# A change to a kernel

A Trainium2 kernel in raw Bass. Each change is traced through the code before it is run; then its result is given, and at the end why.

## The inputs

From the reference program:

~~~python
D_MODEL = 1024
BATCH = 1
SEQ = 256
DEPTH = 2
ATTN_HEADS = 8
ATTN_KV_HEADS = 2
ATTN_HEAD_DIM = D_MODEL // ATTN_HEADS
ATTN_WIDTH = ATTN_HEADS * ATTN_HEAD_DIM
ATTN_KV_WIDTH = ATTN_KV_HEADS * ATTN_HEAD_DIM
ATTN_ROT_DIM = ATTN_HEAD_DIM // 4
IDX_HEADS = 8
IDX_DIM = 64
IDX_ROT_DIM = IDX_DIM // 4
INDEX_TOPK = 256
Q_BLOCK = 128
ROPE_THETA = 500000.0
GDN_HEADS = 8
GDN_DK = 128
GDN_DV = 128
GDN_QK_WIDTH = GDN_HEADS * GDN_DK
GDN_WIDTH = GDN_HEADS * GDN_DV
GDN_QKV_WIDTH = 2 * GDN_QK_WIDTH + GDN_WIDTH
CONV_K = 4
CHUNK = 64
N_BRANCH = 2
NORM_EPS = 1e-6
IN_SPLITS = [
    ATTN_WIDTH,
    ATTN_KV_WIDTH,
    ATTN_KV_WIDTH,
    ATTN_WIDTH,
    IDX_HEADS * IDX_DIM,
    IDX_DIM,
    IDX_HEADS,
    GDN_QKV_WIDTH,
    GDN_WIDTH,
    GDN_HEADS,
    GDN_HEADS,
    N_BRANCH * D_MODEL,
]
IN_COLS = sum(IN_SPLITS)
IN_SPLIT_IDX = [sum(IN_SPLITS[:i + 1]) for i in range(len(IN_SPLITS) - 1)]
N_MIXERS = 4
HEADS_PER_GROUP = 4
NSA_HEADS = HEADS_PER_GROUP
def setup_inputs(seed=0):
    out = dict(first_inputs(seed))
    for name, value in second_inputs(seed + 1).items():
        if name != "x":
            out[name + "_2"] = value
    return out
def setup_inputs(seed=0):
    import zlib
    import numpy as np
    out = dict(_drawn_inputs(seed))
    spreads = {}
    factors = {'gdn_norm_gain': 2.714,
     'nsa_qk_gain_2': 4.113,
     'diff_qk_gain_2': 3.167,
     'gla_norm_2': 3.37,
     'hgrn_norm_2': 3.337,
     'ple_norm_2': 38.636,
     'diff_lambda_2': 4.219,
     'diff_norm_2': 5.619,
     'norm_ffn_2': 3.002}
    for name, (base, spread) in spreads.items():
        noise = np.random.default_rng([zlib.crc32(name.encode()), seed]).standard_normal(out[name].shape)
        drawn = base * np.exp(spread * noise) if base else spread * noise
        out[name] = __import__('jax').numpy.asarray(drawn.astype(out[name].dtype))
    for name, factor in factors.items():
        out[name] = (out[name] * factor).astype(out[name].dtype)
    return out
~~~

## The kernel

This version passes the check below. Parts that the changes do not touch are left out, as marked.

~~~python
import math
from contextlib import ExitStack
import numpy as np
import concourse.bass as bass
from concourse import mybir
P = 128
S = 256
T = S // P
D = 1024
KD = D // P
DEPTH = 2
F32 = mybir.dt.float32
# ... lines 13 to 26 left out
W_P1B = GATE0 - ZB0
HD = 64
(NQ0, KC0, KS0, VS0, KW0, VW0, NG0, DQ0, DK0, DV0, GQ0, GK0, GV0, GLR0, GOG0, RQ0, RF0, RI0, ROG0, COLS2) = (
    0, 256, 384, 448, 512, 576, 640, 652, 908, 1164, 1420, 1548, 1676, 1932, 1948, 2204, 2460, 2716, 2972, 3228)
NCMP, CMP_L, CMP_S = 15, 32, 16
FF = 3584
NE = 8
PLE = 256
LEVELS = 7
RING = 7
# ... lines 37 to 46 stand in the diff
    ctx = ExitStack()
    with ctx:
        sems = {}
        def sem(name):
            if name not in sems:
                sems[name] = ctx.enter_context(nc.semaphore(name))
            return sems[name]
        CHAINS = {
            "cmp_by_tensor": ("cmp_hT", "cmp_kv", "cmp_kT", "cmp_scores", "cmp_pT", "cmp_out"),
            "cmp_by_scalar": ("cmp_silu", "cmp_ksq", "cmp_kroot", "cmp_kT_out", "cmp_scaled", "cmp_exp", "cmp_pT_out"),
# ... lines 57 to 64 left out
        CHAINED = {name: (chain, i, len(names)) for chain, names in CHAINS.items() for i, name in enumerate(names)}
# ... lines 66 to 74 left out
        x_t = sb("x", T * D)
        X = x_t[:, :].rearrange("p (t d) -> p t d", t=T)
        ht_t = sb("hT", KD * S)
        HT = ht_t[:, :].rearrange("p (k s) -> p k s", k=KD)
        xn_t = sb("xn", T * D)
        XN = xn_t[:, :].rearrange("p (t d) -> p t d", t=T)
        mix_t = sb("mix", T * D)
        MIX = mix_t[:, :].rearrange("p (t d) -> p t d", t=T)
        ring = sb("ring", RING * HALF)
        ident_t = sb("ident", P)
        IDENT = ident_t[:, :]
# ... lines 86 to 109 left out
        GAINC = cols_t[:, 0:64]
        TAPS = cols_t[:, 64:256].rearrange("p (l k c) -> p l k c", l=DEPTH, k=CONV)
        rows_t = sb("param_rows", 2440)
        at = [0]
        def rows(n):
            at[0] += n
            return rows_t[:, at[0] - n:at[0]]
        R_GDN = rows(DEPTH * DK)
        R_KI = rows(DEPTH * IDX_D)
        R_DT = rows(DEPTH * GH)
        R_EA = rows(DEPTH * GH)
        R_NSA = rows(DEPTH * 4 * HD)
        R_DQK = rows(DEPTH * 2 * 32)
        R_LAM = rows(DEPTH * 4 * 32)
        R_DN = rows(DEPTH * HD)
        R_GLAN = rows(DEPTH * HD)
        R_HGN = rows(DEPTH * HD)
        CMPPOS = rows(DEPTH * CMP_L)
        GLAB = rows(DEPTH)
# ... lines 129 to 143 left out
        w2_t = sb("cmp_w2", DEPTH * 2 * 2 * HD)
        W2 = w2_t[:, :].rearrange("p (l j k n) -> p l j k n", l=DEPTH, j=2, k=2)
        router_t = sb("router", KD * NE)
        ROUTER = router_t[:, :].rearrange("p (k e) -> p k e", k=KD)
        AREA = 22720
        area = sb("area", AREA)
        def view(a, n):
            assert a + n <= AREA
            return area[:, a:a + n]
        psum = ctx.enter_context(nc.psum_tensor("psum", [P, 8, 512], F32))
        PS = psum[:, :, :]
# ... lines 155 to 171 left out
        WOVEN = ("p1", "zb", "gate")
        TILES, LOADS = [], []
        def half_view(n, shape):
            k, w = shape
            r = slot_of(n)
            return ring[:, r * HALF:r * HALF + k * w].rearrange("p (k w) -> p k w", k=k)
        def kview(w):
            return w.rearrange("(k p) n -> p k n", p=P)
        def tile(group, w, c0, n, evac, nk=KD):
            per = nk if nk * n <= HALF else nk // 2
            first = len(LOADS)
            for k in range(0, nk, per):
                LOADS.append(((per, n), [(None, kview(w)[:, k:k + per, c0:c0 + n])]))
            bank = 0 if group[0] in WOVEN else 2 * (len(TILES) % 2)
            TILES.append(dict(group=group, n=n, c0=c0, evac=evac, first=first, halves=nk // per, per=per, nk=nk,
                              end=len(LOADS), bank=bank))
        def span(group, w, c0, c1, evac, nk=KD):
# ... lines 189 to 192 left out
        for L in range(DEPTH):
            w = A["w_in"][L]
# ... lines 195 to 198 left out
            span(("gate", L), w, GATE0, COLS1, "act")
            span(("out", L), A["w_out"][L], 0, D, "dve")
        for L in range(DEPTH):
            span(("u", L), A["w_in_2"][L], 0, COLS2, "act")
            CMPW[L] = len(LOADS)
            for q in range(4):
                src = A["nsa_cmp_w1_2"][L].rearrange("j (l d) n -> j d l n", d=HD)
                LOADS.append(((8, 256), [(j, src[j, :, 8 * q:8 * q + 8, :]) for j in range(2)]))
            span(("out2", L), A["w_out_2"][L], 0, D, "dve")
            if L % 2 == 0:
                for c in range(0, FF, 512):
                    tile(("ffn", L), A["ffn_w_gate_2"][0], c, 512, "act")
                    tile(("ffn", L), A["ffn_w_up_2"][0], c, 512, "dve")
                DOWN[L] = len(LOADS)
                for k in range(0, FF // P, 2):
                    LOADS.append(((2, D), [(None, kview(A["ffn_w_down_2"][0])[:, k:k + 2, :])]))
            else:
                MOE0 = len(LOADS)
                MOE1 = MOE0 + NE * PER_EXPERT
                for _ in range(NE * PER_EXPERT):
                    LOADS.append(None)
            span(("pg", L), A["ple_w_gate_2"][L], 0, D, "act")
            span(("pp", L), A["ple_w_proj_2"][L], 0, D, "dve", PLE // P)
        def slot_of(n):
            return (n - MOE1 if n >= MOE1 else n - MOE0) % RING
        LANDED, counts = [], [0] * RING
        for n, load in enumerate(LOADS):
# ... lines 226 to 240 stand in the diff
            kind = TILES[g]["evac"]
            return "gemm_out_" + kind, sum(1 for d in TILES[:g + 1] if d["evac"] == kind)
        def acc(g):
            return PS[:, TILES[g]["bank"]:TILES[g]["bank"] + 2, :]
        def landed(eng, n):
            eng.wait_ge(sem(f"landed{slot_of(n)}"), LANDED[n])
        def used(n):
            return n + 1
        def gemm_begin(pe, g):
# ... lines 250 to 253 left out
        def gemm_steps(pe, gs, lhs, whole=None):
            for g in gs:
                d = TILES[g]
                gemm_begin(pe, g)
                for h in range(d["halves"]):
# ... lines 259 to 262 left out
                    w = half_view(n, (d["per"], d["n"]))
                    for k in range(d["per"]):
                        kk = h * d["per"] + k
# ... lines 266 to 268 left out
                        if (k + 1) % max(1, d["per"] // 4) == 0:
                            if k == d["per"] - 1:
                                last.then_inc(sem("weights_used"), 1)
# ... lines 272 to 275 left out
        def weave(main, other, n_main, n_other):
            done = 0
            for i in range(n_main):
                next(main)
                while (done + 1) * n_main <= (i + 1) * n_other:
                    next(other)
                    done += 1
            assert next(main, "end") == "end" and next(other, "end") == "end"
        def weave_tensor(main, other, n_main, n_other):
            done = 0
            for i in range(n_main):
                due = 4 * (i + 1) * n_other // n_main
                open_end = 4 * (i * n_other // n_main + 1)
                while next(main) == "gap":
# ... lines 290 to 292 left out
                while done < due:
                    next(other)
                    done += 1
            assert next(main, "end") == "end" and next(other, "end") == "end"
        def ht_lhs(k, t):
            return HT[:, k, t * P:(t + 1) * P]
        def transposes(blocks, bank0):
            for b, block in enumerate(blocks):
                for t in range(T):
                    src = block(t)
                    m = src.shape[1]
                    last = nc.tensor.transpose(PS[0:m, bank0 + b // 2, (b % 2) * S + t * P:(b % 2) * S + (t + 1) * P],
                                               src, IDENT)
            return last
        def bc(ap, shape):
            return ap.to_broadcast(shape)
# ... lines 309 to 318 left out
        def norm_dve(s, n, gain):
            s.eng.wait_ge(sem("norm_sums"), n + 1)
            s.after(nc.vector.tensor_scalar(MSQ, SS, 1.0 / D, EPS, ALU.mult, ALU.add).then_inc(sem("norm_means"), 1), "norm_means")
# ... lines 322 to 329 left out
            if gain is not None:
                for half in range(2):
                    s.eng.wait_ge(sem("norm_transposed"), told.get("ht_ready", 0) + 1)
                    ks = slice(4 * half, 4 * half + 4)
# ... lines 334 to 341 left out
        U = view(0, T * (QKV0)).rearrange("p (t c) -> p t c", t=T)
# ... lines 343 to 345 left out
        def proj1_pe(pe, L):
# ... lines 347 to 359 left out
            for i, g in enumerate(group("qkv", L)):
# ... lines 361 to 364 left out
                for j in range(4):
                    for k in range(KD):
# ... lines 367 to 373 left out
                        if j == 3 and k % 4 == 3:
                            last.then_inc(sem("weights_used"), 1)
# ... lines 376 to 381 left out
        def proj1_act(s, L):
# ... lines 383 to 394 left out
            for j, g in enumerate(group("qkv", L)):
                s.eng.wait_ge(sem("weights_used"), used(TILES[g]["end"] - 1))
                src = acc(g).rearrange("p b (j s) -> p (b j) s", j=2)
                s.after(nc.scalar.activation(XC[:, 4 * j:4 * j + 4, 3:3 + S], src, ACT.Copy).then_inc(sem("gemm_out_act"), 1), "gemm_out_act")
# ... lines 399 to 412 left out
            for g in group("ba", L):
                s.eng.wait_ge(sem("weights_used"), used(TILES[g]["end"] - 1))
# ... lines 415 to 418 left out
        SG = [xn_t[:, 1024 * i:1024 * i + 1024].rearrange("p (t c) -> p t c", t=T) for i in range(2)]
        def woven_act(s, names, L):
            for name in names:
                for i, g in enumerate(group(name, L)):
# ... lines 423 to 425 left out
                    s.eng.wait_ge(sem("weights_used"), used(d["end"] - 1))
                    a, b = d["c0"], d["c0"] + d["n"]
                    if name == "p1":
                        parts = [(U[:, :, max(a, lo):min(b, hi)], max(a, lo), min(b, hi), f) for lo, hi, f in
                                 ((0, Z0, ACT.Copy), (Z0, QI0, ACT.Silu), (QI0, QKV0, ACT.Copy))
                                 if max(a, lo) < min(b, hi)]
                    elif name == "zb":
                        parts = [(P1B[:, :, a - ZB0:b - ZB0], a, b, ACT.Silu)]
                    else:
                        if i >= 2:
                            s.eng.wait_ge(sem("gated"), 4 * L + i - 1)
                        parts = [(SG[i % 2], a, b, ACT.Sigmoid)]
                    for dst, lo, hi, f in parts[:-1]:
                        s.do(nc.scalar.activation(dst, acc(g)[:, :, lo - a:hi - a], f))
                    dst, lo, hi, f = parts[-1]
# ... lines 441 to 808 left out
        def attn_pe(pe, n, t, maps, values, outs):
# ... lines 810 to 823 left out
            per = 512 // w
# ... lines 825 to 906 left out
        def rope(s, v, half, f0, tmp):
# ... lines 908 to 912 left out
            for t in range(T):
                at, bt, ct, st, u, w = a[:, t], b[:, t], cos[:, t], sin[:, t], t1[:, t], t2[:, t]
# ... lines 915 to 1031 left out
        def mix_pe(pe, name, L, k):
            blocks = [(lambda t, j=j: MIX[:, t, j * P:(j + 1) * P]) for j in range(KD)]
            pe.wait_ge(sem("mix_ready"), 2 * k + 1)
            transposes(blocks[0:4], 4).then_inc(sem("mix_transposed"), 1)
            pe.wait_ge(sem("mix_ready"), 2 * k + 2)
# ... lines 1037 to 1040 left out
        def mix_act(s, k):
            for half in range(2):
                s.eng.wait_ge(sem("mix_transposed"), 2 * k + half + 1)
# ... lines 1044 to 1046 left out
        def residual_dve(s, name, L):
            gs = group(name, L)
            for i, g in enumerate(gs):
                d = TILES[g]
                s.eng.wait_ge(sem("weights_used"), used(d["end"] - 1))
# ... lines 1052 to 1054 left out
        def gate_dve(s):
            for half in range(2):
                c = slice(512 * half, 512 * half + 512)
                s.after(nc.vector.tensor_tensor(MIX[:, :, c], MIX[:, :, c], OA[:, :, c], ALU.add)
                        .then_inc(sem("mix_ready"), 1), "mix_ready")
# ... lines 1060 to 1084 left out
        def u_act(s, L):
            for g in group("u", L):
                d = TILES[g]
                s.eng.wait_ge(sem("weights_used"), used(d["end"] - 1))
# ... lines 1089 to 1119 left out
        def mixers_pe(pe, L, n0):
            yield
            pe.wait_ge(signal("cmp_x"), reached("cmp_x", L + 1))
            for q in range(4):
# ... lines 1124 to 1129 left out
                last.then_inc(sem("weights_used"), 1)
# ... lines 1131 to 1147 left out
            nc.tensor.transpose(PS[:, 6, 0:P], KCD.rearrange("p r d -> p (r d)"), IDENT).then_inc(signal("cmp_kT"), 1)
# ... lines 1149 to 1196 left out
        def mixers_act(s, L, n0):
            yield
            yield
            s.eng.wait_ge(sem("weights_used"), used(CMPW[L] + 3))
            s.after(nc.scalar.activation(HSB[0:32, :], PS[0:32, 4, 0:256], ACT.Silu).then_inc(signal("cmp_silu"), 1), "cmp_silu")
# ... lines 1202 to 1242 left out
        def prep_dve(s, L):
# ... lines 1244 to 1254 left out
            for i, (c, g) in enumerate(((KS0, 6), (KW0, 8))):
                src = bc(U2[:, :, c:c + HD].unsqueeze(2), [P, T, 2, HD])
# ... lines 1257 to 1388 left out
        def gla_pe(pe, L):
# ... lines 1390 to 1394 left out
            def out(u):
# ... lines 1396 to 1400 left out
                dst = PS[:, 3, (4 * t + h) * HD:(4 * t + h + 1) * HD]
# ... lines 1402 to 1522 left out
        def post_dve(s, L):
# ... lines 1524 to 1528 left out
            for t in range(T):
# ... lines 1530 to 1535 left out
                else:
                    s.after(ins.then_inc(sem("mix_ready"), 1), "mix_ready")
            s.do(nc.vector.tensor_tensor(MIX[:, :, 512:768], MIX[:, :, 512:768], U2[:, :, GOG0:GOG0 + 256], ALU.mult))
            s.after(nc.vector.tensor_tensor(MIX[:, :, 768:D], MIX[:, :, 768:D], U2[:, :, ROG0:ROG0 + 256], ALU.mult).then_inc(sem("mix_ready"), 1), "mix_ready")
# ... lines 1540 to 1542 left out
        def ffn_pe(pe, L):
            gs = group("ffn", L)
            def turn(f):
                pe.wait_ge(sem("gemm_out_dve"), evacuated(gs[2 * f + 1])[1])
                if f >= 2:
                    pe.wait_ge(sem("ffn_HT"), f - 1)
                transposes([(lambda t, j=j: HTOK[f % 2][:, t, j * P:(j + 1) * P]) for j in range(4)], 4 + 2 * (f % 2))\
                    .then_inc(sem("ffn_T"), 1)
            for f in range(7):
                gemm(pe, gs[2 * f], ht_lhs)
                gemm(pe, gs[2 * f + 1], ht_lhs)
                if f:
                    turn(f - 1)
            turn(6)
            pe.wait_ge(sem("ffn_HT"), 7)
            for i in range(14):
                n = DOWN[L] + i
                landed(pe, n)
                w = half_view(n, (2, D))
# ... lines 1562 to 1567 left out
                last.then_inc(sem("weights_used"), 1)
        def ffn_act(s, L):
# ... lines 1570 to 1575 left out
            for f in range(7):
                s.eng.wait_ge(sem("weights_used"), used(TILES[gs[2 * f]]["end"] - 1))
                if f >= 2:
                    s.eng.wait_ge(sem("gemm_out_dve"), evacuated(gs[2 * f - 3])[1])
                s.after(nc.scalar.activation(SGF[f % 2], acc(gs[2 * f]), ACT.Silu).then_inc(sem("gemm_out_act"), 1), "gemm_out_act")
# ... lines 1581 to 1584 left out
        def ffn_dve(s, L):
            gs = group("ffn", L)
            for f in range(7):
                g = gs[2 * f + 1]
                s.eng.wait_ge(sem("weights_used"), used(TILES[g]["end"] - 1))
# ... lines 1590 to 1593 left out
            s.eng.wait_ge(sem("weights_used"), used(DOWN[L] + 13))
# ... lines 1595 to 1597 left out
        SGP = view(12464, T * D).rearrange("p (t c) -> p t c", t=T)
        TMP = view(14512, T * 512).rearrange("p (t c) -> p t c", t=T)
        def ple_pe(pe, L, whole):
            pe.wait_ge(sem("ple_loaded"), 16 * (L + 1))
            transposes([(lambda t, j=j: PP[:, t, j * P:(j + 1) * P]) for j in range(2)], 4).then_inc(sem("ple_T"), 1)
            for i, g in enumerate(group("pg", L)):
# ... lines 1604 to 1607 left out
        def ple_act(s, L):
            s.eng.wait_ge(sem("ple_T"), L + 1)
            s.after(nc.scalar.activation(PPT, PS[:, 4, :].rearrange("p (k s) -> p k s", k=2), ACT.Copy).then_inc(sem("ple_pT"), 1), "ple_pT")
            for g in group("pg", L):
                d = TILES[g]
                s.eng.wait_ge(sem("weights_used"), used(d["end"] - 1))
                s.after(nc.scalar.activation(SGP[:, :, d["c0"]:d["c0"] + 512], acc(g), ACT.Sigmoid).then_inc(sem("gemm_out_act"), 1), "gemm_out_act")
        def ple_dve(s, L):
            s.eng.wait_ge(sem("gemm_out_act"), evacuated(group("pg", L)[-1])[1])
            for g in group("pp", L):
                d = TILES[g]
                c = slice(d["c0"], d["c0"] + 512)
                s.eng.wait_ge(sem("weights_used"), used(d["end"] - 1))
                s.after(nc.vector.tensor_tensor(TMP, SGP[:, :, c], acc(g), ALU.mult).then_inc(sem("gemm_out_dve"), 1), "gemm_out_dve")
                s.do(nc.vector.tensor_tensor(X[:, :, c], X[:, :, c], TMP, ALU.add))
            s.after(nc.vector.tensor_copy(SS[:, 0:1], SS[:, 0:1]).then_inc(sem("x_updated"), 1), "x_updated")
        PALL = view(0, T * (NE + 1) * CAP).rearrange("p (t e s) -> p t e s", t=T, e=NE + 1)
        WSEL = view(1728, T * NE * CAP).rearrange("p (t e s) -> p t e s", t=T, e=NE)
        PWT = view(3264, NE * S).rearrange("p (e s) -> p e s", e=NE)
# ... lines 1627 to 1637 stand in the diff
        MASK, EXPL, COMB, SLOT = [view(ROUTE + 96 + 16 * i, 16).rearrange("p (t e) -> p t e", t=T) for i in range(4)]
# ... lines 1639 to 1680 stand in the diff
            for t in range(T):
                for k in range(KD):
                    last = nc.tensor.matmul(PS[:, 4, t * NE:(t + 1) * NE], ht_lhs(k, t), ROUTER[:, k, :],
                                            start=k == 0, stop=k == KD - 1)
            last.then_inc(sem("moe_logits"), 1)
            pe.wait_ge(sem("moe_mask"), 1)
            nc.tensor.matmul(PS[:, 5, 0:NE], SUPPER, MASK[:, 0, :], start=True, stop=True)
            nc.tensor.matmul(PS[:, 5, NE:2 * NE], ONES, MASK[:, 0, :], start=True, stop=False)
            nc.tensor.matmul(PS[:, 5, NE:2 * NE], SUPPER, MASK[:, 1, :], start=False, stop=True)
# ... lines 1690 to 1692 left out
        def route_dve(s):
            s.do(nc.vector.memset(view(ROUTE, 192), NONCAUSAL))
# ... lines 1695 to 1715 left out
        def pass_dve(s, r):
            if r:
                s.do(nc.vector.tensor_scalar(SLOT, SLOT, -float(CAP), None, ALU.add))
            s.do(nc.vector.memset(PALL[:, :, NE, :], 0.0))
            for t in range(T):
                s.do(nc.vector.tensor_tensor(PALL[:, t, 0:NE, :], bc(IOTA.unsqueeze(1), [P, NE, CAP]),
                                             bc(SLOT[:, t].unsqueeze(2), [P, NE, CAP]), ALU.is_equal))
                ins = nc.vector.tensor_tensor(WSEL[:, t], PALL[:, t, 0:NE, :], bc(COMB[:, t].unsqueeze(2), [P, NE, CAP]),
# ... lines 1724 to 1726 left out
            ins.then_inc(ms("placed"), 1)
            nc.vector.memset(PWE, 0.0).then_inc(ms("PWE"), 1)
            nc.vector.memset(YT, 0.0).then_inc(ms("YT"), 1)
            for b in range(BLOCKS):
                nc.vector.memset(YE[:, b, :], 0.0).then_inc(ms("YE"), 1)
            s.eng.wait_ge(ms("YE"), 3 + r * PASS["YE"])
        def pass_pe(pe, r):
            def gather(e):
                for k in range(KD):
                    for t in range(T):
                        last = nc.tensor.matmul(PS[:, 6 + k // 4, (k % 4) * CAP:(k % 4 + 1) * CAP],
                                                XN[:, t, k * P:(k + 1) * P],
                                                PALL[:, t, bass.ds(e, 1), :].rearrange("p a s -> p (a s)"),
                                                start=t == 0, stop=t == 1)
                last.then_inc(ms("gather"), 1)
            def scatter(t):
                for dh in range(2):
# ... lines 1744 to 1795 stand in the diff
            gather(0)
            for e in range(NE):
                for t in range(T):
                    c = ((e % 2) * T + t) * P
                    last = nc.tensor.transpose(PS[0:CAP, 2 + e // 2, c:c + P], WSEL[:, t, e, :], IDENT)
            last.then_inc(ms("placedT"), 1)
# ... lines 1802 to 1831 stand in the diff
            pe.wait_ge(ms("PWE"), NE + 1 + r * PASS["PWE"])
            pe.wait_ge(ms("YT"), NE + 1 + r * PASS["YT"])
            pe.wait_ge(ms("XG"), NE + 1 + r * PASS["XG"])
            scatter(0)
            pe.wait_ge(ms("added"), 2 * NE + 1 + r * PASS["added"])
            scatter(1)
        def pass_act(act, r):
            act.wait_ge(ms("placedT"), 1 + r * PASS["placedT"])
            nc.scalar.activation(PWT[0:CAP], PS[0:CAP, 2:6, :].rearrange("p b c -> p (b c)")
# ... lines 1841 to 1856 stand in the diff
                                         ACT.Copy).then_inc(ms("HT"), 1)
                act.wait_ge(ms("YT"), e + 1 + r * PASS["YT"])
                for b in range(BLOCKS):
                    if b < 2:
                        act.wait_ge(ms("down"), 2 * e + (b + 1) + r * PASS["down"])
                    else:
                        expert_used(act, r, e, PER_EXPERT)
                    nc.scalar.activation(YE[:, b, :], PS[:, b, 0:256], ACT.Copy).then_inc(ms("YE"), 1)
        def pass_loop_dve(s, r):
            dve = s.eng
            def evacuate(e):
                dve.wait_ge(ms("gather"), e + (1 + r * PASS["gather"]))
                nc.vector.tensor_tensor(XG.rearrange("p (b k) s -> p b k s", b=2),
                                        PS[:, 6:8, 0:4 * CAP].rearrange("p b (k s) -> p b k s", k=4),
                                        bc(GAINC[:, 40:48].rearrange("p (b k) -> p b k", b=2).unsqueeze(3),
                                           [P, 2, 4, CAP]), ALU.mult).then_inc(ms("XG"), 1)
            def add(e, t):
# ... lines 1874 to 1888 stand in the diff
                    dve.wait_ge(ms("YE"), 3 * e + (b + 4 + r * PASS["YE"]))
                    for j in range(4):
                        ins = nc.vector.tensor_copy(YT[32 * b:32 * b + 32, 256 * j:256 * j + 256],
                                                    YE[32 * j:32 * j + 32, b, :])
                ins.then_inc(ms("YT"), 1)
            add(NE, 0)
            add(NE, 1)
            dve.wait_ge(ms("added"), 2 * NE + 2 + r * PASS["added"])
        def pass_loads(sp, r):
            with sp.Fori(0, NE) as e:
                for j in range(PER_EXPERT):
# ... lines 1900 to 1908 stand in the diff
            count = eng.value_load(cnt_i[0:1, 0:1], min_val=0, max_val=S)
            with eng.If(count > CAP):
                body()
        PSTAGE = view(0, 3 * P).rearrange("p (a c) -> p a c", a=3)
        LBT = [view(512 + 16 * i, 4) for i in range(4)]
        def rows_of(a):
            return a.rearrange("a b -> (a b)") if len(a.shape) == 2 else a.rearrange("a b c -> (a b c)")
        PARAMS = [(R_GDN, A["gdn_norm_gain"]), (R_KI, A["idx_k_gain"]), (R_DT, A["dt_bias"]), (R_EA, A["a_log"]),
                  (R_NSA, A["nsa_qk_gain_2"]), (R_DQK, A["diff_qk_gain_2"]), (R_LAM, A["diff_lambda_2"]),
                  (R_DN, A["diff_norm_2"]), (R_GLAN, A["gla_norm_2"]), (R_HGN, A["hgrn_norm_2"])]
        def load_cols(eng):
            for i, name in enumerate(("norm_gain", "norm_attn_2", "norm_ffn_2", "ple_norm_2")):
                eng.dma_start(PSTAGE[16 * i:16 * i + 16, 0, :], A[name].rearrange("l (k p) -> (l k) p", p=P))\
                    .then_inc(sem("col_params"), 16)
            for L in range(DEPTH):
                eng.dma_start(PSTAGE[0:96, 1 + L, :], A["conv_w"][L].rearrange("k (c p) -> (k c) p", p=P))\
                    .then_inc(sem("col_params"), 16)
        OTHERS = [(pos_t[:, :], A["positions"].rearrange("b (t p) -> p (b t)", p=P))]
        OTHERS += [(dst, rows_of(src).partition_broadcast(P)) for dst, src in PARAMS]
        for L in range(DEPTH):
            OTHERS.append((WG2[0:16, L * P:(L + 1) * P], A["gla_w_gate2_2"][L]))
            OTHERS.append((GLAB[:, L:L + 1], A["gla_b_gate_2"][L:L + 1, :].rearrange("a p -> p a")))
            for j in range(2):
                OTHERS.append((CMPPOS[64 * j:64 * j + 64, L * CMP_L:(L + 1) * CMP_L],
                               A["nsa_cmp_pos_2"][L, j].rearrange("l d -> d l")))
                OTHERS.append((W2[:, L, j], A["nsa_cmp_w2_2"][L, j].rearrange("(k p) n -> p k n", p=P)))
            OTHERS.append((LBC[:, L:L + 5:4], A["hgrn_lb_logits_2"][L].rearrange("(i p) -> p i", p=P)))
        OTHERS.append((ROUTER, kview(A["moe_router_2"][0])))
        def load_params(eng, a, b):
            for dst, src in OTHERS[a:b]:
                eng.dma_start(dst, src, allow_slow_non_contiguous=True).then_inc(sem("params"), 16)
        N_COLS, N_PARAMS = 4 + DEPTH, len(OTHERS)
        assert N_PARAMS <= 32
        def setup_pool(s):
            g = nc.gpsimd
            def triangle(dst, fill_where_not, base, step, cm, op=ALU.is_ge):
                s.do(g.affine_select(out=dst, in_=dst, compare_op=op, fill=fill_where_not, base=base,
                                     pattern=step, channel_multiplier=cm))
            s.do(g.memset(IDENT, 0.0))
            s.after(g.affine_select(out=IDENT, in_=IDENT, compare_op=ALU.not_equal, fill=1.0, base=0,
# ... lines 1949 to 1957 left out
            for dst, base, step, cm in ((UPPER, 0, 1, -1), (SUPPER, -1, 1, -1)):
                s.do(g.memset(dst, 1.0))
                triangle(dst, 0.0, base, [[step, P]], cm)
            for dst, value, base, step, cm in ((UBIAS, NEG, 0, 1, -1), (SLOWER, -NEG, -1, -1, 1)):
                s.do(g.memset(dst, 0.0))
                triangle(dst, value, base, [[step, P]], cm)
            for r in (slice(0, 64), slice(64, 128)):
                s.do(g.tensor_copy(IDENT2[r], IDENT[r, r]))
            wide_low = view(1024, P)
            for l in range(LEVELS):
# ... lines 1968 to 1976 left out
                for dst, lo, hi in ((wide_low, n, 2 * n - 1), (MT[:, l, :], 0, n - 1)):
                    triangle(dst, 0.0, -lo, pat, 1)
                    triangle(dst, 0.0, hi, neg, -1)
                if l < LEVELS - 1:
                    for r in (slice(0, 64), slice(64, 128)):
                        s.do(g.tensor_copy(MS[r, l, :], wide_low[r, r]))
            s.do(g.tensor_copy(MT[:, LEVELS, :], IDENT))
# ... lines 1984 to 1992 left out
        def setup_pe(pe):
            pe.wait_ge(sem("ident_ready"), 1)
            pe.wait_ge(sem("col_params"), 16 * N_COLS)
            nc.tensor.transpose(PS[:, 0, 0:64], PSTAGE[0:64, 0, :], IDENT[0:64, 0:64])
            for L in range(DEPTH):
                last = nc.tensor.transpose(PS[:, 0, 64 + 96 * L:160 + 96 * L], PSTAGE[0:96, 1 + L, :],
                                           IDENT[0:96, 0:96])
# ... lines 2000 to 2003 left out
        def setup_dve(s):
            s.eng.wait_ge(sem("params"), 16 * N_PARAMS)
            s.eng.wait_ge(sem("consts_ready"), 1)
            for L in range(DEPTH):
# ... lines 2008 to 2014 left out
                row = slice(L * HD, (L + 1) * HD)
# ... lines 2016 to 2029 left out
        def setup_act(s):
            s.eng.wait_ge(sem("params"), 16 * N_PARAMS)
            s.do(nc.scalar.activation(R_EA, R_EA, ACT.Exp))
            for L in range(DEPTH):
                s.eng.wait_ge(sem("lam_sum"), L + 1)
                s.after(nc.scalar.activation(LAMS, LAMS, ACT.Exp).then_inc(sem("lam_exp"), 1), "lam_exp")
            s.eng.wait_ge(sem("lb_shifted"), 1)
            s.do(nc.scalar.activation(LBT[1][:, 0:2], LBT[1][:, 0:2], ACT.Exp))
            s.after(nc.scalar.activation(LBT[2][:, 0:2], LBT[2][:, 0:2], ACT.Exp).then_inc(sem("lb_exp"), 1), "lb_exp")
        RFINAL = view(0, D)
        block = ctx.enter_context(nc.Block())
        @block.sync
        def _(sp):
            sp.dma_start(X, A["x"].rearrange("b (t p) d -> p (b t) d", p=P)).then_inc(sem("x_loaded"), 16)
# ... lines 2044 to 2053 stand in the diff
                shape, parts = load
                if n >= RING:
                    sp.wait_ge(sem("weights_used"), freed_before(n))
                for j, src in parts:
                    dst = half_view(n, shape)
                    if j is not None:
                        dst = dst[64 * j:64 * j + 64]
                    sp.dma_start(dst, src).then_inc(sem(f"landed{slot_of(n)}"), 16)
            sp.wait_ge(sem("out_ready"), 1)
            sp.dma_start(out.rearrange("b (t p) d -> p (b t) d", p=P), X).then_inc(sem("out_written"), 16)
            sp.wait_ge(sem("out_written"), 16)
        @block.gpsimd
        def _(pool):
            s = Steps(pool, "pool")
            setup_pool(s)
            for L in range(DEPTH):
# ... lines 2070 to 2075 left out
            pool.dma_start(RFINAL, A["final_gain"].partition_broadcast(P)).then_inc(sem("final_gain"), 16)
            s.fence()
            for L in range(DEPTH):
# ... lines 2079 to 2082 left out
                pool.dma_start(PP, A["p_2"][L].rearrange("b (t p) c -> p (b t) c", p=P))\
                    .then_inc(sem("ple_loaded"), 16)
                s.fence()
            pool.wait_ge(sem("ple_loaded"), 16 * DEPTH)
        @block.scalar
        def _(act):
            s = Steps(act, "act")
            n = at_n = 0
            for L in range(DEPTH):
# ... lines 2092 to 2097 left out
                weave(dsa_act(s, L, at_n), woven_act(s, ["zb", "gate"], L), DSA_STEPS, halves(["zb", "gate"], L))
# ... lines 2099 to 2105 left out
            for L in range(DEPTH):
# ... lines 2107 to 2114 left out
                mix_act(s, DEPTH + L)
# ... lines 2116 to 2131 left out
        def _(dve):
# ... lines 2133 to 2151 left out
            s.after(nc.vector.tensor_tensor(X, XN, bc(RFINAL.unsqueeze(1), [P, T, D]), ALU.mult).then_inc(sem("x_updated"), 1), "x_updated")
# ... lines 2153 to 2257 left out
~~~

## The check

Each version is built for the chip and then run in the instruction-level simulator with its race detector on. The run must end, and the outputs must be finite and agree with the reference within bounds. A version can fail by a data race, a semaphore race, a deadlock, NaN or inf, wrong values, a read of memory that it has not written, or a refusal by the build. The simulator fills memory that was never written with NaN and refuses most reads of bytes that still belong to an earlier tile.

## Change 1, to the kernel above

~~~diff
--- before.py
+++ after.py
@@ -37,10 +37,9 @@
 HALF = 2048
 PIECE = 448
 GROUP = 2 * PIECE
-MOE_RING = 8
+MOE_RING = 12
 MOE_SLOT = 4 * PIECE
-DOWN_SLOTS = 16
-PER_EXPERT = 4 * 8 + DOWN_SLOTS
+PER_EXPERT = 32 + 16
 CAP = 96
 BLOCKS = CAP // 32
 def blocks_kernel(nc, A, out):
@@ -226,15 +225,17 @@
             if load:
                 counts[slot_of(n)] += 16 * len(load[1])
             LANDED.append(counts[slot_of(n)])
-        assert PER_EXPERT % MOE_RING == 0 and RING * HALF == MOE_RING * MOE_SLOT
+        assert PER_EXPERT % MOE_RING == 0
+        def place(n):
+            if not MOE0 <= n < MOE1:
+                return slot_of(n) * HALF, HALF
+            return (n - MOE0) % MOE_RING * MOE_SLOT, MOE_SLOT
         def freed_before(n):
-            if MOE0 <= n < MOE0 + MOE_RING:
-                return MOE0 - RING + ((n - MOE0 + 1) * MOE_SLOT - 1) // HALF + 1
-            if MOE1 <= n < MOE1 + RING:
-                return MOE1 - MOE_RING + ((n - MOE1 + 1) * HALF - 1) // MOE_SLOT + 1
-            if MOE0 <= n < MOE1:
-                return n - MOE_RING + 1
-            return n - RING + 1
+            a, w = place(n)
+            m = n - 1
+            while m >= 0 and not (place(m)[0] < a + w and a < sum(place(m))):
+                m -= 1
+            return m + 1
         def group(name, L):
             return [g for g, d in enumerate(TILES) if d["group"] == (name, L)]
         def evacuated(g):
@@ -1627,11 +1628,10 @@
         PWE = view(5312, S)
         XG = view(5568, KD * CAP).rearrange("p (k s) -> p k s", k=KD)
         HET = view(6336, 7 * BLOCKS * P).rearrange("p (c b s) -> p c b s", c=7, b=BLOCKS)
-        SGE = view(9024, BLOCKS * PIECE).rearrange("p (b n) -> p b n", b=BLOCKS)
-        HE = view(10368, BLOCKS * GROUP).rearrange("p (b n) -> p b n", b=BLOCKS)
-        YE = view(13056, BLOCKS * 256).rearrange("p (b n) -> p b n", b=BLOCKS)
-        YT = view(13824, D)
-        ROUTE = 14848
+        HE = view(9024, BLOCKS * GROUP).rearrange("p (b n) -> p b n", b=BLOCKS)
+        YE = view(11712, BLOCKS * 256).rearrange("p (b n) -> p b n", b=BLOCKS)
+        YT = view(12480, D)
+        ROUTE = 13504
         LOGX = view(ROUTE, T * 16).rearrange("p (t e) -> p t e", t=T)
         LW = view(ROUTE + 32, T * 16).rearrange("p (t e) -> p t e", t=T)
         RPL, TOP = [view(ROUTE + 64 + 16 * i, 16).rearrange("p (t e) -> p t e", t=T) for i in range(2)]
@@ -1639,42 +1639,33 @@
         ESUM, CNT = view(ROUTE + 160, 2), view(ROUTE + 162, 1)
         cnt_i = sb("busiest_expert", 1, I32)
         IOTA = iota_t[:, 0:CAP]
-        def expert_slot(j, a, n):
-            c = (j % MOE_RING) * MOE_SLOT + a
-            return ring[:, c:c + n]
-        def expert_parts(e, j):
+        MORE = AREA - (MOE_RING - RING * HALF // MOE_SLOT) * MOE_SLOT
+        def expert_slot(j, a, n, step=1):
+            c = place(MOE0 + j)[0] + a
+            if c < RING * HALF:
+                return ring[:, c:c + n:step]
+            c += MORE - RING * HALF
+            return area[:, c:c + n:step]
+        def expert_part(e, j):
             if j < 32:
-                q, k = divmod(j, 8)
-                v = A[("moe_w_gate_2", "moe_w_up_2")[q % 2]].rearrange("x e (k p) (j n) -> p (x e k) j n", p=P, j=4)
-                c = PIECE * (q // 2)
-                return [(expert_slot(j, 0, MOE_SLOT).rearrange("p (a j n) -> p a j n", a=1, j=4),
-                         v[:, bass.ds(e * KD + k, 1), :, c:c + PIECE])]
-            v = A["moe_w_down_2"].rearrange("x e (k p) n -> p (x e k) n", p=P)
-            parts, at, end = [], 7 * (j - 32), 7 * (j - 32) + 7
-            while at < end:
-                upto = min(end, at // 4 * 4 + 4)
-                n = 256 * (upto - at)
-                parts.append((expert_slot(j, 256 * (at - 7 * (j - 32)), n).rearrange("p (a n) -> p a n", a=1),
-                              v[:, bass.ds(e * (FF // P) + down_chunk(at // 4), 1), 256 * (at % 4):256 * (at % 4) + n]))
-                at = upto
-            return parts
-        def down_chunk(i):
-            return 7 * (i % 4) + i // 4
-        PER_SLOT = [sum(16 * len(expert_parts(0, j)) for j in range(i, PER_EXPERT, MOE_RING)) for i in range(MOE_RING)]
+                q, k, half = j // 16, j % 16 // 2, j % 2 if j > 1 else 1 - j
+                v = A[("moe_w_gate_2", "moe_w_up_2")[q]].rearrange("x e (k p) n -> p (x e k) n", p=P)
+                return (expert_slot(j, 0, MOE_SLOT).rearrange("p (a n) -> p a n", a=1),
+                        v[:, bass.ds(e * KD + k, 1), MOE_SLOT * half:MOE_SLOT * half + MOE_SLOT])
+            v = A["moe_w_down_2"].rearrange("x e (p i) n -> p (x e) (i n)", p=P)
+            c = MOE_SLOT * (j - 32)
+            return expert_slot(j, 0, MOE_SLOT).rearrange("p (a n) -> p a n", a=1), v[:, bass.ds(e, 1), c:c + MOE_SLOT]
         def expert_landed(eng, r, e, j):
-            i = j % MOE_RING
-            upto = sum(16 * len(expert_parts(0, a)) for a in range(i, j + 1, MOE_RING))
-            if r == 0:
-                eng.wait_ge(sem(f"moe_landed{i}"), e * PER_SLOT[i] + upto)
-            else:
-                eng.wait_ge(sem(f"o_landed{i}"), e * PER_SLOT[i] + (upto + (r - 1) * NE * PER_SLOT[i]))
+            per = PER_EXPERT // MOE_RING
+            eng.wait_ge(sem(f"moe_landed{j % MOE_RING}"), e * (16 * per) + 16 * (j // MOE_RING + 1 + r * NE * per))
         def expert_used(eng, r, e, j):
             if r == 0:
                 eng.wait_ge(sem("weights_used"), e * PER_EXPERT + (MOE0 + j))
             else:
                 eng.wait_ge(sem("o_used"), e * PER_EXPERT + (j + (r - 1) * NE * PER_EXPERT))
         PASS = dict(placed=1, placedT=1, PWT=1, PWE=NE + 1, YE=3 * NE + 3, YT=NE + 1, gather=NE + 1, XG=NE + 1,
-                    scatter=2 * NE + 2, added=2 * NE + 2, sg=2 * NE, h=2 * NE, T=7 * NE, HT=7 * NE, down=2 * NE)
+                    scatter=2 * NE + 2, added=2 * NE + 2, sg=2 * NE, h=2 * NE,
+                    T=7 * NE, HT=7 * NE, down=2 * NE)
         def ms(name):
             return sem("moe_" + name)
         def route_pe(pe):
@@ -1744,52 +1735,57 @@
                     last = nc.tensor.matmul(PS[:, 6 + dh, :], PWE[0:CAP, t * P:(t + 1) * P],
                                             YT[0:CAP, 512 * dh:512 * dh + 512], start=True, stop=True)
                 last.then_inc(ms("scatter"), 1)
-            def piece(e, q):
-                for k in range(KD):
-                    expert_landed(pe, r, e, 8 * q + k)
-                    for b in range(BLOCKS):
-                        if q == 0 and k == 0:
-                            pe.wait_ge(ms("YE"), 3 * e + (b + 1 + r * PASS["YE"]))
-                        for j in range(4):
-                            last = nc.tensor.matmul(PS[32 * j:32 * j + 32, 3 * (q % 2) + b, 0:PIECE],
-                                                    XG[:, k, 32 * b:32 * b + 32],
-                                                    expert_slot(8 * q + k, PIECE * j, PIECE),
-                                                    start=k == 0, stop=k == KD - 1)
-                    last.then_inc(sem(("weights_used", "o_used", "o_used")[r]), 1)
+            def wide(e, q, k0, k1):
+                for k in range(k0, k1):
+                    for i, p in enumerate((1, 0) if (q, k) == (0, 0) else (0, 1)):
+                        slot = 16 * q + 2 * k + i
+                        expert_landed(pe, r, e, slot)
+                        if (q, k) == (1, 0):
+                            pe.wait_ge(ms("sg"), 2 * e + (p + 1) + r * PASS["sg"])
+                        for b in range(BLOCKS):
+                            if (q, k, p) == (0, 0, 0):
+                                pe.wait_ge(ms("YE"), 3 * e + (b + 1 + r * PASS["YE"]))
+                            for j in range(4):
+                                last = nc.tensor.matmul(PS[32 * j:32 * j + 32, 3 * p + b, 0:PIECE],
+                                                        XG[:, k, 32 * b:32 * b + 32],
+                                                        expert_slot(slot, j, MOE_SLOT - j, 4),
+                                                        start=k == 0, stop=k == KD - 1)
+                        last.then_inc(sem(("weights_used", "o_used", "o_used")[r]), 1)
             def turn(e, c):
                 pe.wait_ge(ms("h"), 2 * e + (1 if c < 3 else 2) + r * PASS["h"])
                 if c >= 2:
                     pe.wait_ge(ms("HT"), 7 * e + (c - 1) + r * PASS["HT"])
                 for b in range(BLOCKS):
-                    last = nc.tensor.transpose(PS[:, 6 + c % 2, b * P:(b + 1) * P], HE[:, b, c * P:(c + 1) * P], IDENT)
+                    last = nc.tensor.transpose(PS[:, 6 + c % 2, b * P:(b + 1) * P], HE[:, b, c::7], IDENT)
                 last.then_inc(ms("T"), 1)
             def down_matmul(i, b, jj):
                 flat = 4 * i + jj
-                return nc.tensor.matmul(PS[32 * jj:32 * jj + 32, b, 0:256],
+                last = nc.tensor.matmul(PS[32 * jj:32 * jj + 32, b, 0:256],
                                         HET[:, i // 4, b, 32 * (i % 4):32 * (i % 4) + 32],
                                         expert_slot(32 + flat // 7, 256 * (flat % 7), 256),
                                         start=i == 0, stop=i == 27)
+                if b == 2 and flat % 7 == 6:
+                    last.then_inc(sem(("weights_used", "o_used", "o_used")[r]), 1)
+                return last
+            def down_landed(e, i):
+                for flat in range(4 * i, 4 * i + 4):
+                    if flat % 7 == 0:
+                        expert_landed(pe, r, e, 32 + flat // 7)
             def down(e, c):
                 pe.wait_ge(ms("HT"), 7 * e + (c + 1) + r * PASS["HT"])
                 for i in range(4 * c, 4 * c + 4):
-                    for jj in range(4):
-                        if i == jj == 0 or (4 * i + jj) % 7 == 0:
-                            expert_landed(pe, r, e, 32 + (4 * i + jj) // 7)
+                    down_landed(e, i)
                     for b in range(BLOCKS):
                         for jj in range(4):
-                            last = down_matmul(i, b, jj)
-                    if (4 * i + 4) // 7 > 4 * i // 7:
-                        last.then_inc(sem(("weights_used", "o_used", "o_used")[r]), 1)
+                            down_matmul(i, b, jj)
             def down_last(e):
                 pe.wait_ge(ms("HT"), 7 * e + 7 + r * PASS["HT"])
-                for q in (14, 15):
-                    expert_landed(pe, r, e, 32 + q)
+                for i in range(24, 28):
+                    down_landed(e, i)
                 for b in range(BLOCKS):
                     for i in range(24, 28):
                         for jj in range(4):
                             last = down_matmul(i, b, jj)
-                            if b == 2 and (i, jj) in ((24, 1), (26, 0), (27, 3)):
-                                last.then_inc(sem(("weights_used", "o_used", "o_used")[r]), 1)
                     if b < 2:
                         last.then_inc(ms("down"), 1)
             pe.wait_ge(ms("placed"), 1 + r * PASS["placed"])
@@ -1802,30 +1798,29 @@
             pe.wait_ge(ms("PWT"), 1 + r * PASS["PWT"])
             with pe.Fori(0, NE) as e:
                 pe.wait_ge(ms("XG"), e + 1 + r * PASS["XG"])
-                piece(e, 0)
+                wide(e, 0, 0, 3)
                 pe.wait_ge(ms("PWE"), e + 1 + r * PASS["PWE"])
                 pe.wait_ge(ms("YT"), e + 1 + r * PASS["YT"])
                 scatter(0)
-                piece(e, 1)
+                wide(e, 0, 3, 6)
                 pe.wait_ge(ms("added"), 2 * e + 1 + r * PASS["added"])
                 scatter(1)
-                pe.wait_ge(ms("sg"), 2 * e + 1 + r * PASS["sg"])
-                piece(e, 2)
+                wide(e, 0, 6, 8)
+                wide(e, 1, 0, 8)
                 pe.wait_ge(ms("added"), 2 * e + 2 + r * PASS["added"])
-                for c in range(3):
-                    turn(e, c)
-                piece(e, 3)
-                pe.wait_ge(ms("sg"), 2 * e + 2 + r * PASS["sg"])
+                turn(e, 0)
+                turn(e, 1)
                 down(e, 0)
+                turn(e, 2)
                 turn(e, 3)
+                down(e, 1)
                 turn(e, 4)
-                down(e, 1)
                 turn(e, 5)
+                down(e, 2)
                 turn(e, 6)
-                down(e, 2)
+                down(e, 3)
                 pe.wait_ge(ms("HT"), 7 * e + 7 + r * PASS["HT"])
                 gather(e + 1)
-                down(e, 3)
                 down(e, 4)
                 down(e, 5)
                 down_last(e)
@@ -1841,16 +1836,13 @@
                                  .rearrange("p (e s) -> p e s", e=NE), ACT.Copy).then_inc(ms("PWT"), 1)
             act.wait_ge(ms("PWT"), 1 + r * PASS["PWT"])
             with act.Fori(0, NE) as e:
-                def gate(p):
-                    expert_used(act, r, e, 16 * p + 8)
-                    if p:
-                        act.wait_ge(ms("h"), 2 * e + 1 + r * PASS["h"])
-                    nc.scalar.activation(SGE, PS[:, 0:3, 0:PIECE], ACT.Silu).then_inc(ms("sg"), 1)
-                gate(0)
+                for p in range(2):
+                    expert_used(act, r, e, 15 + p)
+                    nc.scalar.activation(HE[:, :, PIECE * p:PIECE * p + PIECE], PS[:, 3 * p:3 * p + 3, 0:PIECE], ACT.Silu)\
+                        .then_inc(ms("sg"), 1)
                 act.wait_ge(ms("scatter"), 2 * e + 2 + r * PASS["scatter"])
                 nc.scalar.activation(PWE[0:CAP], PWT[0:CAP, bass.ds(e, 1), :].rearrange("p a s -> p (a s)"), ACT.Copy)\
                     .then_inc(ms("PWE"), 1)
-                gate(1)
                 for c in range(7):
                     act.wait_ge(ms("T"), 7 * e + (c + 1) + r * PASS["T"])
                     nc.scalar.activation(HET[:, c], PS[:, 6 + c % 2, 0:BLOCKS * P].rearrange("p (b s) -> p b s", b=BLOCKS),
@@ -1874,15 +1866,15 @@
                 dve.wait_ge(ms("scatter"), 2 * e + (t + 1 + r * PASS["scatter"]))
                 nc.vector.tensor_tensor(X[:, t, :], X[:, t, :], banks(6, 2), ALU.add).then_inc(ms("added"), 1)
             def hidden(e, p):
-                expert_used(dve, r, e, 16 * p + 16)
+                expert_used(dve, r, e, 31 + p)
                 dve.wait_ge(ms("sg"), 2 * e + (p + 1) + r * PASS["sg"])
-                nc.vector.tensor_tensor(HE[:, :, PIECE * p:PIECE * p + PIECE], SGE, PS[:, 3:6, 0:PIECE], ALU.mult)\
-                    .then_inc(ms("h"), 1)
+                h = HE[:, :, PIECE * p:PIECE * p + PIECE]
+                nc.vector.tensor_tensor(h, h, PS[:, 3 * p:3 * p + 3, 0:PIECE], ALU.mult).then_inc(ms("h"), 1)
             evacuate(0)
             with dve.Fori(0, NE) as e:
                 add(e, 0)
+                add(e, 1)
                 hidden(e, 0)
-                add(e, 1)
                 hidden(e, 1)
                 evacuate(e + 1)
                 for b in range(BLOCKS):
@@ -1900,9 +1892,10 @@
                     if j < MOE_RING:
                         sp.wait_ge(ms("YE"), 3 * e + (3 + r * PASS["YE"]))
                     else:
-                        sp.wait_ge(sem("o_used"), e * PER_EXPERT + (j - MOE_RING + 1 + (r - 1) * NE * PER_EXPERT))
-                    for dst, src in expert_parts(e, j):
-                        sp.dma_start(dst, src).then_inc(sem(f"o_landed{j % MOE_RING}"), 16)
+                        n = freed_before(MOE0 + j) - MOE0 + (r - 1) * NE * PER_EXPERT
+                        sp.wait_ge(sem("o_used"), e * PER_EXPERT + n)
+                    dst, src = expert_part(e, j)
+                    sp.dma_start(dst, src).then_inc(sem(f"moe_landed{j % MOE_RING}"), 16)
             sp.wait_ge(ms("scatter"), 2 * NE + 2 + r * PASS["scatter"])
         def overflow(eng, body):
             eng.wait_ge(sem("moe_count"), 1)
@@ -2044,10 +2037,13 @@
             load_cols(sp)
             for n, load in enumerate(LOADS):
                 if load is None:
-                    sp.wait_ge(sem("weights_used"), freed_before(n))
+                    if freed_before(n):
+                        sp.wait_ge(sem("weights_used"), freed_before(n))
                     e, j = divmod(n - MOE0, PER_EXPERT)
-                    for dst, src in expert_parts(e, j):
-                        sp.dma_start(dst, src).then_inc(sem(f"moe_landed{j % MOE_RING}"), 16)
+                    if freed_before(n) == 0:
+                        sp.wait_ge(sem("mix_ready"), 4 * DEPTH)
+                    dst, src = expert_part(e, j)
+                    sp.dma_start(dst, src).then_inc(sem(f"moe_landed{j % MOE_RING}"), 16)
                     if n == MOE1 - 1:
                         overflow(sp, lambda: (pass_loads(sp, 1), pass_loads(sp, 2)))
                     continue
~~~

### Trace

1. The diff, hunk by hunk.
   - Constants: MOE_RING goes from 8 to 12, and PER_EXPERT stays 48.
   - `freed_before` is now computed by an overlap search over the new `place`.
   - Area views: SGE is gone. HE is at 9024, YE at 11712, YT at 12480, ROUTE at 13504.
   - `expert_slot` spills into `area` from MORE. `expert_part` is one DMA per slot. The landed semaphores are `moe_landed0..11` for all passes.
   - PE: `piece` becomes `wide` (banks 0-5), `turn` reads `HE[:, b, c::7]`, and the down increments move.
   - PE loop order changes.
   - ACT writes silu straight to HE. DVE multiplies in place, and both adds come first.
   - `pass_loads` and the sync queue get new waits, including `mix_ready` at 4 * DEPTH.

2. Slot geometry. MOE_SLOT = 1792 and RING * HALF = 14336 = 8 * 1792, so slots 0-7 lie in `ring`. Slots 8-11 start at 14336, 16128, 17920 and 19712. MORE = 22720 - 4 * 1792 = 15552, and slot 11 ends at 15552 + 7168 = 22720, exactly AREA. The MoE views end at: HET 6336 + 2688 = 9024, HE 9024 + 2688 = 11712, YE + 768 = 12480, YT + 1024 = 13504, ROUTE + 192 = 13696. Nothing meets 15552. SGP ends at 14512 and TMP at 15536, also below it.

3. `freed_before` by hand.
   - MOE0: place (0, 1792). The search meets MOE0-7 (half slot 0) and returns MOE0-6, as the old formula did.
   - MOE0+1: 1792..3584 meets half slot 1, which is MOE0-6, and returns MOE0-5.
   - MOE0+7: 12544..14336 meets half slot 6 and returns MOE0.
   - MOE0+8..11: no earlier load overlaps, so it returns 0.
   - MOE0+12: meets MOE0 and returns MOE0+1.
   - MOE1: 0..2048 needs slots 0 and 1. The highest user is MOE1-11, giving MOE1-10.
   - MOE1+6: 12288..14336 meets slot 7 (MOE1-5), giving MOE1-4.
   All cover the last reader, provided increments come in load order.

4. Could the first area loads overwrite live mixer data? They wait for `sem("mix_ready")` at 8. `mix_pe` waits for 2k+1 and 2k+2 with k up to 3, so 8 is the last MIX write, the `post_dve` product with `U2[... ROG0 ...]`. The MoE layer is L = 1, so the L = 0 FFN is finished too. The sync queue has already issued `out2`, and MOE0+7 waits until those weights are used, so no cycle arises. The locations of PP and PPT and any norm scratch are in left-out lines, so nothing is concluded from them.

5. Are columns and rows still matched? For j = 0, half = 1 and for j = 1, half = 0; `wide` uses p = 1, 0 at (0, 0). Slot 16 has half 0 and p 0. Strip j takes columns 1792p + 4m + j, 448 of them, from `expert_slot(slot, j, MOE_SLOT - j, 4)`, ending exactly at the slot's end. So HE partition 32j+s at u = 448p + m holds hidden column 4u + j. `c::7` gives u = 7v + c, 128 values, so HET[v, c, b, 32j+s] is column 28v + 4c + j. The down view is `(p i) n`, row 28v + i, and `down_matmul` takes c = i // 4 and j = i % 4: row 28v + i. Column offset 256 * (4i + jj) in `(i n)` is i * 1024 + 256 * jj. It matches.

6. Down increments. flat % 7 == 6 at b == 2 occurs for 6, 13, ..., 111: 16 times, with 32 from `wide` making 48. In `down_last` they fall at 97, 104 and 111, as before. b = 2 is last in each i (and outermost in `down_last`), so no reader of the slot follows. Landed waits come at flat 0, 7, ..., 105. Slot 13 is waited for at flat 91 (i = 22) and still read at 96 and 97, after that wait. Matmuls complete in program order by the Trainium skill's TensorE page, so the counts are sound.

7. Landed counts. One DMA of 16 per load, 4 per slot per expert: e = 0, j = 0 is 16; e = 1, j = 13 is 64 + 32 = 96; r = 1 adds 8 * 4 * 16 = 512. Can two DMAs of one slot be in flight together? The next one waits for the slot's use, which follows its landing. In passes 1 and 2, j < 12 waits for YE of the preceding expert, and j = 12 waits for o_used 1. These hold.

8. PSUM in `wide`. Bank 3p+b, quadrant j: six banks, four quadrants each, one open group per bank and quadrant, so `start` at k = 0 clears only its own. At e = 0 banks 3-5 are written first; `placedT` transposes used 2-5, and PE waited for PWT. For later e, `turn` with c >= 3 waited for h 2e+2 of the preceding expert, which is when DVE read 3-5. Banks 0-2 wait for YE 3e+b+1. Gate to up: ACT waits for used 15 (slot 14, p 0) and 16 (slot 15, p 1), then increments sg; PE waits for 2e+p+1 before overwriting that half. DVE waits for used 31 and 32, slots 30 and 31. ACT on 3-5 beside PE on 0-2 is a different bank.

9. Down into banks 0-2: `turn(e, 0)` waited for h 2e+1, which follows the DVE read of 0-2. Banks 6-7: scatter, then `added` 2e+2 before `turn(e, 0)`; `turn` at c waits for HT of c-2; `gather` waits for HT 7e+7; the next scatter follows XG e+2. No open pair.

10. HE reuse. ACT writes HE for e+1 after used 15 of e+1, which completes after the transposes of e. DVE reads HE after sg, one PSUM input and one SBUF input, fp32. `turn` waits for h. ACT's p = 1 write touches the other half. XG is overwritten after `gather(e+1)` signals, behind all `wide` matmuls.

11. Does the new order deadlock? PE: PWE e+1 and YT e+1 come from the previous round. Scatter 0, added 2e+1, scatter 1; sg needs only slots 14 and 15. DVE's add 1 needs scatter 2e+2, which PE issues before `wide(e, 0, 6, 8)`, so moving it before hidden(0) blocks nothing. ACT: both gates, then scatter 2e+2, then T. `down(e, 0)` needs HT 7e+1 after `turn(e, 0)`; `turn(e, 5)` needs HT 7e+4, fed by `turn(e, 3)`. Last trip e = 7: `gather(8)` uses PALL column NE, which is memset. No cycle.

12. Operand legality: stepped slices already occur (`L:L+5:4`). The step-4 fp32 moving operand and step-7 transpose input are plain free-dimension steps. DMA views are [128, 1, 1792] on both sides. PWE is memset before its first read.

13. Weighing. No printed line gives a failure. The riskiest new access is the DMA into area columns 15552..22720, closed by the `mix_ready` wait at 8, with a residual risk from unseen area users. The forecast is that the version passes.

Verdict before the run: it passes the check (chance of passing: 84 in 100).

### Result

The version failed with a data race.

~~~text
RaceCondition: Single-core race (core 0)
WRITE(area) without proper synchronization with prior op READ(area) which is PE instruction #4523, but this WRITE is only synchronized with PE instructions through #4522.
Prior Instruction I-11986 :  PE Matmult wait:S[moe_h]>=R[PE_tmp_11711] out=[dt.float32@psum_set+3072:[[4096, 128], [1, 128]]] in=[dt.float32@ident_set:[[128, 128], [1, 128]], dt.float32@area_set+9024:[[22720, 128], [7, 128]]] start_tensor_calc=True stop_tensor_calc=True is_transpose=True tile_size=(128, 128) tile_position=(0, 0) 
Current Instruction I-6421 : DVE TensorTensor wait:S[moe_sg]>=R[DVE_tmp_6406] out=[dt.float32@area_set+9472:[[22720, 128], [896, 3], [1, 448]]] in=[dt.float32@area_set+9472:[[22720, 128], [896, 3], [1, 448]], dt.float32@psum_set+1536:[[4096, 128], [512, 3], [1, 448]]] op=AluOpType.mult  update:S[moe_h]++1
~~~

## Trying a fix

The current instruction is the DVE product of `hidden(e, 1)`: area 9472 is HE column 448, three blocks of 448. The prior one is the PE transpose of `turn(e, 0)`, b = 0: it starts at HE's base 9024 with step 7 and count 128, so it reaches column 7 * 127 = 889 and reads both halves. The change made the slice `c::7`, yet `turn` still waits for `moe_h` 2e+1 when c < 3, a rule that fitted contiguous 128-column slices. After `hidden(e, 0)` PE may therefore read columns 448 onward while DVE multiplies them. Turns 0, 1 and 2 share the slip. Each needs 2e+2; the single wait in `turn` supplies it and keeps the stepped layout that `down_matmul` relies on.

~~~diff
--- before.py
+++ after.py
@@ -1753,5 +1753,5 @@
                         last.then_inc(sem(("weights_used", "o_used", "o_used")[r]), 1)
             def turn(e, c):
-                pe.wait_ge(ms("h"), 2 * e + (1 if c < 3 else 2) + r * PASS["h"])
+                pe.wait_ge(ms("h"), 2 * e + 2 + r * PASS["h"])
                 if c >= 2:
                     pe.wait_ge(ms("HT"), 7 * e + (c - 1) + r * PASS["HT"])
~~~

Count 2e+2 comes after both products, so every transpose reads a finished HE. No cycle arises: `hidden(e, 1)` needs 32 used slots and `sg` 2e+2, and `wide(e, 1, 0, 8)` supplies the last of those slots before `turn(e, 0)`. Both adds depend on scatters that PE issued earlier. The totals in PASS stay as they are. The remaining risk is a second fault hidden behind this one, likely with an unseen user of the upper area columns. Chance of passing: 87 in 100.

The patched version passed the check.

The run confirms that the stated pair was the fault and that nothing else fails this check; the patched version was not run on a chip. The patch cures it: each turn waits for `2 * e + 2`, the first count that covers both halves. The overlap given up, turns 0 to 2 beside `hidden(e, 1)`, was itself the race. A single such wait before `turn(e, 0)` would also serve, since PE runs the later turns after it.

## Why change 1 failed

A wait must cover the increment of every producer whose columns the read touches. Each strided block takes 64 of its 128 columns from the second half, so only the second product's count covers it. Before the change the blocks `c * P:(c + 1) * P` for c < 3 ended at column 383, and c = 3 was the first to cross 448.

A chip would be harmed. The engines run independently, as the Trainium skill's architecture page says, so the transpose could take second-half columns that hold silu(gate) without the up factor.

The trace in hindsight. Step 10 went wrong: "`turn` waits for h" closed the read of HE without asking which value of h covers which columns. Step 9 even quoted the value: "`turn(e, 0)` waited for h 2e+1, which follows the DVE read of 0-2". That is true for the PSUM banks, but it was never applied to HE.

Step 5 had already derived u = 7v + c with 128 values, so v = 64 gives u = 448 for c = 0. Setting that beside `PIECE * p:PIECE * p + PIECE` and the unchanged `1 if c < 3 else 2` would have shown the race before the run.

Step 13's "No printed line gives a failure" was false: the printed `turn` and `hidden` give it, and the riskiest new access was the strided read of HE, not the DMA into the area. The counts in steps 3, 6 and 7 agree with the printed code.

To carry over. When a change turns contiguous blocks of a buffer into a strided read, recompute for every semaphore threshold on that buffer which producer increments cover all the columns that the read touches. A threshold split by block index, such as `1 if c < 3 else 2`, belongs to the old layout.
